# A change to a kernel

A Trainium2 kernel in Tile. Each change is traced through the code before it is run; then its result is given, and at the end why.

## The inputs

From the reference program:

~~~python
D_MODEL = 1024
BATCH = 1
SEQ = 128
DEPTH = 2
DEC_BATCH = 1
DEC_SEQ = 256
PAST_LEN = 128
GRID_W = 64
N_HEADS = 8
QK_NOPE = 64
QK_ROPE = 32
V_HEAD = 64
Q_LORA = 384
KV_LORA = 256
AXIS_ROPE = QK_ROPE // 2
ROPE_THETA = 10000.0
Q_BLOCK = 128
W_CONF = D_MODEL // 4
CONF_K = 31
W_SC = D_MODEL // 4
SC_K = 3
W_FN = D_MODEL // 4
FN_GROUPS = 4
FN_GROUP_W = W_FN // FN_GROUPS
N_BRANCH = 4
FF_HIDDEN = ((8 * D_MODEL // 3 + 255) // 256) * 256
EPS = 1e-6
OFF_QA = 0
OFF_KVA = OFF_QA + Q_LORA
OFF_CONF = OFF_KVA + KV_LORA + QK_ROPE
OFF_SC = OFF_CONF + 2 * W_CONF
OFF_FN = OFF_SC + 3 * W_SC
OFF_GATE = OFF_FN + W_FN
IN_COLS = OFF_GATE + N_BRANCH * D_MODEL
kernel_name = 'hybrid_mla_conv_fourier_diffusion_step'
_drawn_inputs = setup_inputs
def setup_inputs(seed: int = 0) -> dict:
    key = jax.random.key(seed)
    ks = iter(jax.random.split(key, 40))
    def nrm(shape, scale):
        return jax.random.normal(next(ks), shape, jnp.float32) * scale
    def gain(shape):
        return 1.0 + nrm(shape, 0.02)
    d = D_MODEL
    return {
        'x_prompt': nrm((BATCH, SEQ, d), 1.0),
        'x_sample': nrm((DEC_BATCH, DEC_SEQ, d), 1.0),
        'cache_ckv': nrm((DEC_BATCH, DEPTH, PAST_LEN, KV_LORA), 1.0),
        'cache_krope': nrm((DEC_BATCH, DEPTH, PAST_LEN, QK_ROPE), 1.0),
        'c': nrm((DEC_BATCH, d), 1.0),
        'c_ctx': nrm((d,), 1.0),
        'w_ada': nrm((DEPTH, d, 6 * d), 0.5 * d ** -0.5),
        'b_ada': nrm((DEPTH, 6 * d), 0.01),
        'g_norm1': gain((DEPTH, d)),
        'g_norm2': gain((DEPTH, d)),
        'w_in': nrm((DEPTH, d, IN_COLS), d ** -0.5),
        'g_qa': gain((DEPTH, Q_LORA)),
        'w_qb': nrm((DEPTH, Q_LORA, N_HEADS * (QK_NOPE + QK_ROPE)), Q_LORA ** -0.5),
        'g_kva': gain((DEPTH, KV_LORA)),
        'w_kvb': nrm((DEPTH, KV_LORA, N_HEADS * (QK_NOPE + V_HEAD)), KV_LORA ** -0.5),
        'w_o_mla': nrm((DEPTH, N_HEADS * V_HEAD, d), (N_HEADS * V_HEAD) ** -0.5),
        'w_conf_dw': nrm((DEPTH, CONF_K, W_CONF), CONF_K ** -0.5),
        'b_conf_dw': nrm((DEPTH, W_CONF), 0.01),
        'g_conf_ln': gain((DEPTH, W_CONF)),
        'b_conf_ln': nrm((DEPTH, W_CONF), 0.01),
        'w_conf_pw': nrm((DEPTH, W_CONF, d), W_CONF ** -0.5),
        'w_sc_conv': nrm((DEPTH, SC_K, W_SC), SC_K ** -0.5),
        'w_sc_out': nrm((DEPTH, W_SC, d), W_SC ** -0.5),
        'w_fn': nrm((DEPTH, W_FN, d), W_FN ** -0.5),
        'w_out': nrm((DEPTH, d, d), d ** -0.5),
        'w_ffn_gate': nrm((DEPTH, d, FF_HIDDEN), d ** -0.5),
        'w_ffn_up': nrm((DEPTH, d, FF_HIDDEN), d ** -0.5),
        'w_ffn_down': nrm((DEPTH, FF_HIDDEN, d), FF_HIDDEN ** -0.5),
        'g_final': gain((d,)),
    }
def setup_inputs(seed=0):
    import zlib
    import numpy as np
    out = dict(_drawn_inputs(seed))
    spreads = {}
    factors = {'cache_ckv': 5.12,
     'cache_krope': 8.0,
     'b_ada': 3.076,
     'g_norm1': 2.845,
     'g_norm2': 6.742,
     'g_qa': 8.0,
     'g_kva': 7.691,
     'b_conf_dw': 23.988,
     'g_conf_ln': 53.297,
     'b_conf_ln': 182.823,
     'g_final': 20.052}
    for name, (base, spread) in spreads.items():
        noise = np.random.default_rng([zlib.crc32(name.encode()), seed]).standard_normal(out[name].shape)
        drawn = base * np.exp(spread * noise) if base else spread * noise
        out[name] = __import__('jax').numpy.asarray(drawn.astype(out[name].dtype))
    for name, factor in factors.items():
        out[name] = (out[name] * factor).astype(out[name].dtype)
    return out
~~~

## The kernel

This version passes the check below. Parts that the changes do not touch are left out, as marked.

~~~python
from collections import deque
from contextlib import ExitStack
import numpy as np
import concourse.bass as bass
import concourse.tile as tile
from concourse import mybir
from concourse._compat import with_exitstack
from concourse.masks import make_identity
F32 = mybir.dt.float32
F32R = mybir.dt.float32r
AF = mybir.ActivationFunctionType
ALU = mybir.AluOpType
AX = mybir.AxisListType
D = 1024
DEPTH = 2
TP = 128
TS = 256
TT = TP + TS
NH = 8
FF = 2816
EPS = 1e-6
THIRDS = ((0, 7), (7, 14), (14, 22))
ADA_GAP = 2
PE_MODS = ((0, 2), (0, 4), (0, 3), (0, 5), (1, 5))
ROW_MODS = ((1, 1), (1, 0), (1, 2), (1, 4), (1, 3))
ROW_RATE = 0.78
FIRST_PREP = (((0, 1), (1, 0), (1, 1)), ((0, 2), (1, 2), (1, 3), (1, 4)), ((0, 3), (1, 5), (1, 6), (1, 7)),
              ((0, 4), (0, 5)), ((0, 6),), ((0, 7),))
N_RAW = 7
N_SPLIT = 3
AHEAD = 2
GATE_BUDGET = 1.8
BRANCHES = ((3, "w_fn", 2, 1), (2, "w_sc_out", 2, 0), (0, "w_o_mla", 4, 5), (1, "w_conf_pw", 2, 3))
N_R = 30
N_F = 24
PP = slice(0, TP)
SS = slice(TP, TT)
def _rope_perm():
    d = np.arange(32)
    return np.where(d % 16 < 8, d + 8, d - 8)
def _first_cols():
    raw = 640 + np.arange(32)
    tiles = [t * 128 + np.arange(128) for t in range(5)]
    return tiles + [np.concatenate([raw, raw, raw, raw[_rope_perm()]])]
def _layer_blocks(l):
    ar = np.arange(128)
    out = []
    def win(c0):
        return c0 + ar
    def tile8(tag, w, cols):
        for k in range(8):
            out.append((tag, w, l, k, cols))
    def k_outer(tag, tiles):
        for k in range(6):
            for w, cols in tiles:
                out.append((tag, w, l, k, cols))
        for w, cols in tiles:
            for k in (6, 7):
                out.append((tag, w, l, k, cols))
# ... lines 60 to 64 left out
    for t in range(2):
        tile8("fn", "w_in", win(1952 + t * 128))
    for h in range(NH):
        rope = h * 96 + 64 + np.arange(32)
# ... lines 69 to 89 left out
    for a, b in THIRDS:
        for t in range(max(a, 3), b):
            tile8("gu", "w_ffn_gate", win(t * 128))
            tile8("gu", "w_ffn_up", win(t * 128))
        for o in range(8):
            for k in range(a, b):
                out.append(("dn", "w_ffn_down", l, k, win(o * 128)))
    return out
def _plan():
    items = [("a", 0, 1, k) for k in range(8)]
    first = deque(("a", 0, 0, k) for k in range(8))
    bias = deque(("b", k) for k in range(8))
    ada = deque(("a", l, p, k) for l, p in PE_MODS for k in range(8))
    rows = deque(("d", l, p, t) for l, p in ROW_MODS for t in range(8))
    n_rows = len(rows)
    n = 0
    for l in range(DEPTH):
        blocks = _layer_blocks(l)
        n_m = sum(b[0] in ("gu", "dn") for b in blocks) // 8 + 6
        n0 = len(blocks) // 8 - n_m
        for i in range(0, len(blocks), 8):
            items.append(("m", blocks[i:i + 8]))
            n += 1
            j = i // 8 - n0 - 5
            if n <= 5:
                items += [first.popleft() for _ in range((0, 0, 1, 2, 2, 3)[n])]
            elif bias:
                items += [bias.popleft(), bias.popleft()]
            elif l == 0 and j > 0:
                while rows and n_rows - len(rows) < j * ROW_RATE:
                    items.append(rows.popleft())
            elif n % ADA_GAP == 0 and ada:
                items.append(ada.popleft())
    assert not ada and not rows
    return items
class _Slots:
    def __init__(self, pool, n, shape, dt, name):
        self.free = deque(pool.tile(shape, dt, name=f"{name}{i}") for i in range(n))
    def get(self):
        return self.free.popleft()
    def put(self, *ts):
        self.free.extend(ts)
class _Stream:
    def __init__(self, nc, ws, plan, raw_p, split_p, on_ada, before_chunk, mid_chunk):
        self.nc, self.ws, self.items = nc, ws, plan
        self.raw_p, self.split_p = raw_p, split_p
        self.on_ada, self.before_chunk, self.mid_chunk = on_ada, before_chunk, mid_chunk
        self.mains = [i for i, it in enumerate(plan) if it[0] == "m"]
        self.pos = 0
        self.m = 0
        self.n_split = 0
        self.n_dma = 0
        self.raw = {}
        self.halves = {}
        self.cur = None
        self.b = 8
        self.extra = {}
        self.issued = {}
        self.mid_done = True
    def _first_unread(self):
        i = self.pos
        limit = self.mains[self.n_split] if self.n_split < len(self.mains) else len(self.items)
        while i < len(self.items) and self.items[i][0] == "m" and i < limit:
            i += 1
        return i
    def load(self):
        top = min(self._first_unread() + N_RAW, len(self.items))
        while self.n_dma < top:
            i = self.n_dma
            n = 768 if self.items[i][0] == "b" else 1024
            t = self.raw_p.tile([128, 1024], F32, name="raw")
            self.nc.sync.dma_start(out=t[:, 0:n], in_=self.ws[i][:, 0:n])
            self.raw[i] = t
            self.issued[i] = self.m
            self.n_dma += 1
            if i in self.extra:
                self.extra.pop(i)()
    def _hi(self):
        i = self.mains[self.n_split]
        self.load()
        r = self.raw[i]
        hi = self.split_p.tile([128, 1024], F32R, name="whi")
        self.nc.scalar.copy(hi, r)
        self.halves[i] = [hi]
    def _split(self):
        i = self.mains[self.n_split]
        if i not in self.halves:
            self._hi()
        hi, r = self.halves[i][0], self.raw.pop(i)
        lo = self.split_p.tile([128, 1024], F32R, name="wlo")
        self.nc.vector.tensor_tensor(out=lo, in0=r, in1=hi.bitcast(F32), op=ALU.subtract)
        self.halves[i].append(lo)
        self.n_split += 1
    def hi_first(self):
        self._hi()
    def lo_first(self):
        self._split()
    def used(self):
        if self.b >= 4 and not self.mid_done:
            self.mid_done = True
            self.mid_chunk()
        if self.b < 8 or self.m < 4 or self.n_split == len(self.mains):
            return
        i = self.mains[self.n_split]
        self.load()
        if i in self.raw and self.issued[i] < self.m - 1 and i not in self.halves and self.n_split < self.m + AHEAD + 1:
            self._hi()
    def adas(self):
        while self.pos < len(self.items) and self.items[self.pos][0] != "m":
            self.load()
            self.on_ada(self.items[self.pos], self.raw.pop(self.pos))
            self.pos += 1
    def chunk(self):
        if not self.mid_done:
            self.mid_chunk()
        self.mid_done = False
        self.adas()
        self.before_chunk()
        while self.n_split < min(self.m + min(AHEAD, self.m) + 1, len(self.mains)):
            self.load()
            i = self.mains[self.n_split]
            if i not in self.raw or (self.n_split > self.m + 1 and i not in self.halves and self.issued[i] == self.m):
                break
            self._split()
        self.load()
        self.cur = self.halves.pop(self.pos)
        self.blocks = self.items[self.pos][1]
        self.pos += 1
        self.m += 1
        self.b = 0
    def block(self, tag, width=1):
        if self.b == 8:
            self.chunk()
        b = self.b
        assert self.blocks[b][0] == tag, (self.blocks[b][:4], tag)
        self.b += width
        return tuple(t[:, b * 128:(b + width) * 128] for t in self.cur)
class _Tasks:
    def __init__(self):
        self.q = deque()
        self.turn = 0
        self.last = 0
    def add(self, fn, cost=1.0, delay=1, name=None):
        self.q.append((fn, cost, delay, name))
    def first(self, fn, cost=1.0):
        self.q.appendleft((fn, cost, 0, None))
    def run(self, budget):
        self.turn += 1
        fresh = True
        while self.q and self.turn >= self.last + self.q[0][2] and (fresh or self.q[0][1] <= budget):
            fn, cost, _, _ = self.q.popleft()
            fn()
            budget -= cost
            fresh = False
            self.last = self.turn
        return budget
    def until(self, name):
        while any(t[3] == name for t in self.q):
            self.q.popleft()[0]()
        self.last = self.turn
@with_exitstack
def kernel_body(ctx: ExitStack, tc: tile.TileContext, ws, xin, vec, cv, cc, kr, tab_d, dft_d,
# ... lines 252 to 255 left out
    const = ctx.enter_context(tc.tile_pool(name="const", bufs=1))
    raw_p = ctx.enter_context(tc.tile_pool(name="raw_p", bufs=N_RAW))
    split_p = ctx.enter_context(tc.tile_pool(name="split_p", bufs=N_SPLIT))
    act_p = ctx.enter_context(tc.tile_pool(name="act_p", bufs=1))
    soft_p = ctx.enter_context(tc.tile_pool(name="soft_p", bufs=2))
    small = ctx.enter_context(tc.tile_pool(name="small", bufs=8))
    tr_p = ctx.enter_context(tc.tile_pool(name="tr_p", bufs=1))
    rt_p = ctx.enter_context(tc.tile_pool(name="rt_p", bufs=1))
    ps_acc = ctx.enter_context(tc.tile_pool(name="ps_acc", bufs=3, space=bass.MemoryType.PSUM))
    ps_s = ctx.enter_context(tc.tile_pool(name="ps_s", bufs=2, space=bass.MemoryType.PSUM))
    ps_t = ctx.enter_context(tc.tile_pool(name="ps_t", bufs=2, space=bass.MemoryType.PSUM))
    ps_a = ctx.enter_context(tc.tile_pool(name="ps_a", bufs=1, space=bass.MemoryType.PSUM))
    F = _Slots(act_p, N_F, [128, 400], F32, "f")
    R = _Slots(act_p, N_R, [128, 386], F32R, "r")
    x = const.tile([128, 8, TT], F32, name="x")
    vecs = const.tile([128, vec.shape[1]], F32, name="vecs")
    tab = const.tile([128, TS], F32, name="tab")
    dft = const.tile([128, 1536], F32, name="dft")
    ident = const.tile([128, 128], F32, name="ident")
    ones = {n: const.tile([128, 128], F32, name=f"ones{n}") for n in (1024, 384, 256)}
    eps = const.tile([128, 1], F32, name="eps")
    silu_c = const.tile([128, 8, 32], F32, name="silu_c")
    c_tmp = const.tile([128, 2, 8, 2], F32, name="c_tmp")
    mod = const.tile([128, DEPTH, 6, 8, 2], F32, name="mod")
    bias0 = const.tile([128, 6, 2], F32, name="bias0")
    gqa_s = const.tile([128, DEPTH, 3], F32, name="gqa_s")
    dw_h = const.tile([128, DEPTH, 2, 31], F32, name="dw_h")
    ln_h = const.tile([128, 2, DEPTH, 2], F32, name="ln_h")
    kT = const.tile([128, NH, 512], F32, name="kT")
    v_sb = const.tile([128, 4, 512], F32, name="v_sb")
    c_row = kT[:, 0:4, :].rearrange("p a b -> p (a b)")
    junk = v_sb.rearrange("p a b -> p (a b)")
    cpad = [const.tile([128, 429], F32, name=f"cpad{i}") for i in range(2)]
    spad = [const.tile([128, 387], F32, name=f"spad{i}") for i in range(2)]
    def vv(name, *shape):
        o, n = V0[name]
        a = vecs[:, o:o + n]
        if len(shape) == 2:
            return a.rearrange("p (a b) -> p a b", a=shape[0])
        if len(shape) == 3:
            return a.rearrange("p (a b c) -> p a b c", a=shape[0], b=shape[1])
        return a
    b_ada = vv("b_ada", DEPTH, 6, 8)
    g_norm = {1: vv("g_norm1", DEPTH, 8), 2: vv("g_norm2", DEPTH, 8)}
    g_qa = vv("g_qa", DEPTH, 3)
    g_kva = vv("g_kva", DEPTH, 2)
# ... lines 302 to 307 left out
    c_in = vv("c", 8, 2)
    dve, act, pe, pool = nc.vector, nc.scalar, nc.tensor, nc.gpsimd
    AT = slice(0, TT)
    HALVES = ((PP, 0), (SS, 1))
    def mm(out, lhsT, rhs, start=True, stop=True):
        pe.matmul(out, lhsT=lhsT, rhs=rhs, start=start, stop=stop)
    def mm3(out, w, m, start, stop, n=AT):
        mm(out, w[0], m[0][:, n], start, False)
        mm(out, w[0], m[1][:, n], False, False)
        mm(out, w[1], m[0][:, n], False, stop)
    def tt(out, a, b, op):
        dve.tensor_tensor(out=out, in0=a, in1=b, op=op)
    def ts(out, a, s, op):
        dve.tensor_scalar(out=out, in0=a, scalar1=s, scalar2=None, op0=op)
    def stt(out, a, s, b, op0, op1):
        dve.scalar_tensor_tensor(out=out, in0=a, scalar=s, in1=b, op0=op0, op1=op1)
    def actf(out, a, func, **k):
        act.activation(out=out, in_=a, func=func, **k)
    def tables(name):
        act.preload_act_table_set(name)
    def new_acc():
        return ps_acc.tile([128, 512], F32, name="acc")
    def new_s():
        return ps_s.tile([128, 512], F32, name="sps")
    def new_t():
        return ps_t.tile([128, 512], F32, name="tps")
    def sub_hi(src, hi, lo, n=AT):
        tt(lo[:, n], src, hi[:, n].bitcast(F32), ALU.subtract)
    def split(src, n=AT):
        hi, lo = R.get(), R.get()
        act.copy(hi[:, n], src)
        sub_hi(src, hi, lo, n)
        return hi, lo
    held = []
    def hold(*fns):
        old, held[:] = list(held), fns
        for fn in old:
            fn()
    def split_hi(src, n=AT):
        hi, lo = R.get(), R.get()
        act.copy(hi[:, n], src)
        return (hi, lo), lambda: sub_hi(src, hi, lo, n)
    urgent, tasks, slow = _Tasks(), _Tasks(), _Tasks()
    budget = [2.0]
    attn_at, attn_slot = {}, [0]
    ada_ps = [None]
    sh_pad = [None]
    def on_ada(item, raw):
        k = item[-1]
        if item[0] == "d":
            on_row(item, raw)
            return
        if k == 0:
            ada_ps[0] = ps_a.tile([128, 512], F32, name="adaps")
        ps = ada_ps[0]
        n = 192 if item[0] == "b" else 256
        lhsT = sh_pad[0][:, 32 * k:32 * k + 32] if item[0] == "b" else silu_c[:, k, :]
        for j in range(4):
            mm(ps[32 * j:32 * j + 32, 0:n], lhsT, raw[:, n * j:n * j + n], k == 0, k == 7)
        if k == 7:
            if item[0] == "b":
                F.put(sh_pad[0])
            urgent.add(lambda: ada_end(item, ps), 0.5, 0)
    def c_rows():
        nc.sync.dma_start(out=c_row, in_=cv[:, :].rearrange("r d -> (r d)").partition_broadcast(128))
    def c_rows_tanh():
        actf(junk, c_row, AF.Tanh, scale=0.5)
    def c_rows_silu(r):
        z = c_row[:, r * D:(r + 1) * D]
        stt(z, junk[:, r * D:(r + 1) * D], 1.0, z, ALU.add, ALU.mult)
    def on_row(item, raw):
        _, l, p, t = item
        for r in range(2):
            dve.scalar_tensor_tensor(out=junk[:, 0:D], in0=raw, scalar=0.5, in1=c_row[:, r * D:(r + 1) * D],
                                     op0=ALU.mult, op1=ALU.mult, accum_out=mod[:, l, p, t, r:r + 1])
        if t == 7:
            m = mod[:, l, p]
            tt(m, m, b_ada[:, l, p, :, None].to_broadcast([128, 8, 2]), ALU.add)
            mod_end(l, p, m)
    def mod_end(l, p, m):
        if p in (1, 4):
            g = g_norm[1 if p == 1 else 2][:, l, :, None].to_broadcast([128, 8, 2])
            stt(m, m, 1.0, g, ALU.add, ALU.mult)
        elif p == 2:
            ts(m, m, 0.5, ALU.mult)
    def ada_end(item, ps):
        tr = tr_p.tile([128, 256], F32, name="tr")
        if item[0] == "b":
            dve.transpose(out=tr[:, 0:192], in_=ps[:, 0:192])
            dve.tensor_copy(bias0, tr[:, 0:192].rearrange("p (t c) -> p t c", c=32)[:, :, 0:2])
            return
        _, l, p, _ = item
        dve.transpose(out=tr, in_=ps[:, 0:256])
        m = mod[:, l, p]
        tt(m, tr.rearrange("p (t c) -> p t c", c=32)[:, :, 0:2],
           b_ada[:, l, p, :, None].to_broadcast([128, 8, 2]), ALU.add)
        mod_end(l, p, m)
        if p == 0 and l == 0:
            t = F.get()
            sh_pad[0] = t
            dve.memset(t[:, 0:256], 0.0)
            dve.tensor_copy(t[:, 0:256].rearrange("p (k c) -> p k c", c=32)[:, :, 0:2], m)
    def before_chunk():
        urgent.run(9.0)
        for fn in attn_at.get((attn_slot[0], "pe"), ()):
            fn()
    def mid_chunk():
        for fn in attn_at.get((attn_slot[0], "use"), ()):
            fn()
        attn_slot[0] += 1
        slow.run(max(tasks.run(budget[0]), 0.0))
    st = _Stream(nc, ws, plan, raw_p, split_p, on_ada, before_chunk, mid_chunk)
    def proj(tag, hs, out):
        n = len(hs)
        for k in range(n):
            mm3(out, st.block(tag), hs[k], k == 0, k == n - 1)
            st.used()
    def add_sq(src, acc):
        sq = F.get()
        actf(sq[:, AT], src, AF.Square)
        if acc is None:
            return sq
        tt(acc[:, AT], acc[:, AT], sq[:, AT], ALU.add)
        F.put(sq)
        return acc
    def rstd_a(acc, n, ps, start=True):
        mm(ps[:, AT], ones[n], acc[:, AT], start)
        F.put(acc)
        y, a = F.get(), F.get()
        actf(a[:, AT], ps[:, AT], AF.Ln, bias=eps[:, 0:1])
        actf(y[:, AT], a[:, AT], AF.Exp, scale=-0.5)
        return y, a, ps
    def rstd_b(s):
        y, a, ps = s
        tt(a[:, AT], y[:, AT], y[:, AT], ALU.mult)
        stt(a[:, AT], ps[:, AT], EPS, a[:, AT], ALU.add, ALU.mult)
        dve.tensor_scalar(out=a[:, AT], in0=a[:, AT], scalar1=-0.5, scalar2=1.5, op0=ALU.mult, op1=ALU.add)
        tt(y[:, AT], y[:, AT], a[:, AT], ALU.mult)
        F.put(a)
        return y
    norm = {}
    tail_ps = new_t()
    def mods(l, which):
        return (mod[:, l, 1], mod[:, l, 0]) if which == 1 else (mod[:, l, 4], mod[:, l, 3])
    def scale_x(o, src, dst, A):
        for n, j in HALVES:
            ts(dst[:, n], src[:, n], A[:, o, j:j + 1], ALU.mult)
    def x_done(o, l, which):
        xv = x[:, o, :]
        if o == 0:
            tables("natural_log_exp_and_others")
        if which is None:
            xa = F.get()
            ts(xa[:, AT], xv, g_fin[:, o:o + 1], ALU.mult)
            norm["xa", o] = xa
            if o == 7:
                mm(tail_ps[:, AT], ones[1024], norm["ss"][:, AT], True, False)
                norm["ss"] = None
            norm["ss"] = add_sq(xv, norm.get("ss"))
            return
        A, B = mods(l, which)
        xa = F.get()
        scale_x(o, xv, xa, A)
        (hi, lo), low = split_hi(xa[:, AT])
        pool.tensor_copy(hi[:, TT:TT + 2], B[:, o, :])
        pool.tensor_tensor(out=lo[:, TT:TT + 2], in0=B[:, o, :], in1=hi[:, TT:TT + 2].bitcast(F32),
                           op=ALU.subtract)
        norm["xa", o] = xa
        norm["xs", o] = (hi, lo)
        sq = F.get()
        actf(sq[:, AT], xv, AF.Square)
        def add():
            if o == 0:
                norm["ss"] = sq
            else:
                tt(norm["ss"][:, AT], norm["ss"][:, AT], sq[:, AT], ALU.add)
                F.put(sq)
        hold(low, add)
        if o == 7:
            hold()
    def make_h(k, B):
        t = norm.pop(("xa", k))
        hi, lo = R.get(), R.get()
        for n, j in HALVES:
            actf(hi[:, n], t[:, n], AF.Identity, bias=B[:, k, j:j + 1])
            stt(lo[:, n], t[:, n], B[:, k, j:j + 1], hi[:, n].bitcast(F32), ALU.add, ALU.subtract)
        F.put(t)
        return hi, lo
    def k_outer(l, which, evac, plain=False):
        ps = [new_acc() for _ in range(3)] + [new_s() for _ in range(2)] + [new_t()]
        w2 = AT if plain else slice(0, TT + 2)
        B = mods(l, which)[1]
        h = []
        rstd = None
        def finish(i):
            t = norm["xa", i]
            tt(t[:, AT], t[:, AT], rstd[:, AT], ALU.mult)
        for k in range(6):
            for t in range(6):
                mm3(ps[t][:, w2], st.block("ko"), norm["xs", k], k == 0, False, w2)
                st.used()
                if plain and t == 0:
                    for fn, i in FIRST_PREP[k]:
                        (prep, square)[fn](i)
            R.put(*norm.pop(("xs", k)))
            if k == (3 if plain else 0):
                state = rstd_a(norm.pop("ss"), 1024, new_t())
            elif k == (4 if plain else 1):
                rstd = rstd_b(state)
            elif k == (5 if plain else 2):
                for i in range(8):
                    finish(i)
            elif k > 2 and not plain:
                h += [make_h(len(h) + i, B) for i in range(2)]
        for t in range(6):
            for k in (6, 7):
                mm3(ps[t][:, w2], st.block("ko"), norm["xs", k], False, k == 7, w2)
                st.used()
            if t == 2 and plain:
                h += [make_h(i, B) for i in range(8)]
            evac(t, ps[t], rstd)
            if t < 2 and not plain:
                h += [make_h(len(h) + i, B) for i in range(1)]
        for k in (6, 7):
            R.put(*norm.pop(("xs", k)))
        F.put(rstd)
        return h
    def bias_of(ps):
        b = small.tile([128, 2], F32, name="bias")
        dve.tensor_copy(b, ps[:, TT:TT + 2])
        return b
    ctx_in = {}
    def load_ctx(l):
        nc.sync.dma_start(out=kT[64:96, :, TP:2 * TP], in_=kr[l][:, None, :].to_broadcast([32, NH, TP]))
        ctx_in[l] = F.get()
        nc.sync.dma_start(out=ctx_in[l][:, 0:256], in_=cc[l])
    def start():
        act.dma_start(out=vecs, in_=vec)
        def load_x(a, b):
            for k in range(a, b):
                nc.sync.dma_start(out=x[:, k, :], in_=xin[:, k, :])
        def consts():
            load_ctx(0)
            nc.sync.dma_start(out=tab[64:128, :], in_=tab_d)
            nc.sync.dma_start(out=dft, in_=dft_d)
        st.extra[8] = lambda: load_x(0, 4)
        st.extra[9] = lambda: load_x(4, 8)
        st.extra[30] = consts
        dve.memset(silu_c, 0.0)
        dve.memset(eps, EPS)
        for n, t in ones.items():
            dve.memset(t, 1.0 / n)
        make_identity(nc, ident)
        for t in cpad + spad:
            pool.memset(t, 0.0)
        z, th = c_tmp[:, 0], c_tmp[:, 1]
        ts(z, c_in, 0.5, ALU.mult)
        actf(th, z, AF.Tanh)
        stt(silu_c[:, :, 0:2], th, 1.0, z, ALU.add, ALU.mult)
        tables("natural_log_exp_and_others")
        ts(gqa_s, g_qa, float(96.0 ** -0.5), ALU.mult)
        ts(dw_h, w_dw, 0.5, ALU.mult)
        ts(ln_h[:, 0], g_ln, 0.5, ALU.mult)
        ts(ln_h[:, 1], b_ln, 0.5, ALU.mult)
        st.adas()
        st.hi_first()
        urgent.run(9.0)
        st.lo_first()
        prep(0)
    def prep(o):
        t = F.get()
        for n, j in HALVES:
            actf(t[:, n], x[:, o, n], AF.Copy, scale=mod[:, 0, 1, o, j:j + 1])
        norm["xs", o] = split(t[:, AT])
        norm["xa", o] = t
    def square(o):
        sq = F.get()
        actf(sq[:, AT], x[:, o, :], AF.Square)
        if o == 0:
            norm["ss"] = sq
        else:
            acc = norm["ss"]
            pool.tensor_tensor(out=acc[:, AT], in0=acc[:, AT], in1=sq[:, AT], op=ALU.add)
            F.put(sq)
    def mixers(l):
        if l:
            load_ctx(l)
        lat = {}
        lat_b = [bias0[:, t] for t in range(6)] if l == 0 else []
        def add_bias(t, b):
            for n, j in HALVES:
                actf(lat[t][:, n], lat[t][:, n], AF.Identity, bias=b[:, j:j + 1])
        def evac_first(t, ps, rstd):
            u = F.get()
            lat[t] = u
            tt(u[:, AT], ps[:, AT], rstd[:, AT], ALU.mult)
            if l:
                lat_b.append(bias_of(ps))
        h = k_outer(l, 1, evac_first, plain=l == 0)
        nrm = {}
        qn, ckv_s, ckv_pc = [], [], []
        def lat_bias():
            for t in range(6):
                add_bias(t, lat_b[t])
        def lat_sq():
            for key, ks in (("q", (0, 1, 2)), ("c", (3, 4))):
                for k in ks:
                    nrm[key] = add_sq(lat[k][:, AT], nrm.get(key))
        def lat_rstd_a():
            tables("natural_log_exp_and_others")
            nrm["q"] = rstd_a(nrm["q"], 384, new_t())
            nrm["c"] = rstd_a(nrm["c"], 256, new_t())
        def lat_rstd_b():
            for key in "qc":
                nrm[key] = rstd_b(nrm[key])
        def lat_scale():
            for k in range(5):
                u = lat[k]
                g, r = (gqa_s[:, l, k:k + 1], nrm["q"]) if k < 3 else (g_kva[:, l, k - 3:k - 2], nrm["c"])
                stt(u[:, AT], u[:, AT], g, r[:, AT], ALU.mult, ALU.mult)
            F.put(nrm["q"], nrm["c"])
            for k in range(2):
                pool.dma_start(out=out_ckv[l][:, k, :], in_=lat[3 + k][:, PP])
            for k in range(3):
                hi = R.get()
                act.copy(hi[:, AT], lat[k][:, AT])
                qn.append((hi, R.get()))
            for k in range(2):
                u = lat[3 + k]
                hi, lo = R.get(), R.get()
                act.copy(hi[:, 0:TS], u[:, SS])
                ckv_s.append((hi, lo))
                hi, lo = R.get(), R.get()
                act.copy(hi[:, 0:TP], u[:, PP])
                act.copy(hi[:, TP:2 * TP], ctx_in[l][:, k * TP:(k + 1) * TP])
                ckv_pc.append((hi, lo))
        def lat_lo():
            for k in range(3):
                sub_hi(lat[k][:, AT], *qn[k])
            for k in range(2):
                u = lat[3 + k]
                sub_hi(u[:, SS], *ckv_s[k], slice(0, TS))
                sub_hi(u[:, PP], *ckv_pc[k], slice(0, TP))
                sub_hi(ctx_in[l][:, k * TP:(k + 1) * TP], *ckv_pc[k], slice(TP, 2 * TP))
            F.put(ctx_in[l], *(lat[k] for k in range(5)))
        def key_rope():
            u = lat[5]
            act.copy(kT[64:96, 0, PP], u[64:96, PP])
            rt = rt_p.tile([128, TS], F32, name="rt")
            tt(rt[64:96, :], u[96:128, SS], tab[96:128, :], ALU.mult)
            tt(kT[64:96, 0, 256:512], u[64:96, SS], tab[64:96, :], ALU.mult)
            tt(kT[64:96, 0, 256:512], kT[64:96, 0, 256:512], rt[64:96, :], ALU.add)
            F.put(u)
            pool.dma_start(out=out_kr[l], in_=kT[64:96, 0, PP])
        def key_rope_all():
            act.copy(kT[64:96, 1:NH, PP], kT[64:96, 0:1, PP].to_broadcast([32, NH - 1, TP]))
            act.copy(kT[64:96, 1:NH, 256:512], kT[64:96, 0:1, 256:512].to_broadcast([32, NH - 1, TS]))
        def lat_tasks():
            tasks.add(lat_bias, 0.0)
            tasks.add(lat_sq, 1.5, 0)
            tasks.add(key_rope, 1.1, 1)
            tasks.add(lat_rstd_a, 0.0, 1)
            tasks.add(lat_rstd_b, 3.3)
            tasks.add(lat_scale, 2.4, 0)
            tasks.add(lat_lo, 2.8)
            tasks.add(key_rope_all, 0.0, 1, "lat")
# ... lines 674 to 690 left out
        def tap(i, j):
            if j == 0:
                co.append(F.get())
            o = co[i]
            if j == 0:
                dve.tensor_scalar(out=o[:, 0:399], in0=cpad[i][:, 0:399], scalar1=dw_h[:, l, i, 0:1],
                                  scalar2=b_dw[:, l, i:i + 1], op0=ALU.mult, op1=ALU.add)
            else:
                stt(o[:, 0:399], cpad[i][:, j:j + 399], dw_h[:, l, i, j:j + 1], o[:, 0:399],
                    ALU.mult, ALU.add)
# ... lines 701 to 718 left out
        def sc_conv(i):
            s = F.get()
            ts(s[:, 0:385], spad[i][:, 0:385], w_sc[:, l, i, 0:1], ALU.mult)
            for j in (1, 2):
                stt(s[:, 0:385], spad[i][:, j:j + 385], w_sc[:, l, i, j:j + 1], s[:, 0:385],
                    ALU.mult, ALU.add)
            g = gb[i]
            tt(g[:, PP], g[:, PP], s[:, 0:128], ALU.mult)
            tt(g[:, SS], g[:, SS], s[:, 129:385], ALU.mult)
            F.put(s)
        def sc_split(i):
            c_in2.append(split(gb[i][:, AT]))
            F.put(gb[i])
        for i in range(2):
            tasks.add(lambda i=i: sc_conv(i), 1.9, 0)
        fn, d_f, d_in = [], [], []
# ... lines 735 to 755 left out
        def four2(i):
            ps = new_acc()
            a = four[0, i]
            mm(ps[:, PP], a[:, 0:128], dft[:, 1280:1408], True, False)
            mm(ps[:, PP], a[:, 128:256], dft[:, 1408:1536], False, True)
            for t in range(2):
                a = four[1 + t, i]
                mm(ps[:, SS], a[:, 0:128], dft[:, 256 + 256 * t:512 + 256 * t], t == 0, False)
                mm(ps[:, SS], a[:, 128:256], dft[:, 768 + 256 * t:1024 + 256 * t], False, t == 1)
            F.put(*(four[t, i] for t in range(3)))
            four["ps"] = ps
        def four3():
            t = F.get()
            act.copy(t[:, AT], four["ps"][:, AT])
            d_f.append(t)
        def d_split(i):
            d_in.append(split(d_f[i][:, AT]))
            F.put(d_f[i])
# ... lines 774 to 784 left out
        def ln_mean():
            ln["ps"] = ps = new_acc()
            for n, c in ((PP, 0), (SS, 143)):
                for i in range(2):
                    mm(ps[:, n], ones[256], co[i][:, c:c + n.stop - n.start], i == 0, i == 1)
        def ln_center():
            ps = ln["ps"]
            for i in range(2):
                z = F.get()
                tt(z[:, PP], co[i][:, 0:128], ps[:, PP], ALU.subtract)
                tt(z[:, SS], co[i][:, 143:399], ps[:, SS], ALU.subtract)
                F.put(co[i])
                ln[i] = z
        def ln_sq():
            for i in range(2):
                ln["ss"] = add_sq(ln[i][:, AT], ln.get("ss"))
        def ln_rstd_a():
            tables("natural_log_exp_and_others")
            ln["r"] = rstd_a(ln["ss"], 256, new_acc())
            tables("exp_and_others")
# ... lines 805 to 816 left out
        def ln_silu():
            for i in range(2):
                z, t = ln[i], ln["t", i]
                stt(z[:, AT], t[:, AT], 1.0, z[:, AT], ALU.add, ALU.mult)
                F.put(t)
                b_in.append(split(z[:, AT]))
                F.put(z)
# ... lines 824 to 826 left out
        for hd in range(NH):
# ... lines 828 to 832 left out
            rt = rt_p.tile([128, TS], F32, name="rt")
# ... lines 834 to 850 left out
        def scores(hd):
            q = qT[hd]
            ps = [new_s() for _ in range(2)]
            for b in range(2):
                mm(ps[b][:, AT], q[0:96, 128 + 128 * b:256 + 128 * b], kT[0:96, hd, 128:512])
            mm(ps[0][:, TT:512], q[0:96, PP], kT[0:96, hd, PP])
            heads[hd] = ps
        def parts(ps):
            return ((ps[0][:, AT], 0, 384), (ps[1][:, AT], 384, 768), (ps[0][:, TT:512], 768, 896))
        def exps(hd):
            ps = heads[hd]
            mx = small.tile([128, 3], F32, name="mx")
            sm = small.tile([128, 3], F32, name="sm")
            for j, (s, _, _) in enumerate(parts(ps)):
                dve.tensor_reduce(out=mx[:, j:j + 1], in_=s, axis=AX.X, op=ALU.max, negate=True)
            p = soft_p.tile([128, 896], F32, name="p")
            for j, (s, a, b) in enumerate(parts(ps)):
                actf(p[:, a:b], s, AF.Exp, bias=mx[:, j:j + 1], accum_out=sm[:, j:j + 1])
            heads[hd] = (p, sm, ps)
        def shares(hd):
            p, sm, ps = heads[hd]
            dve.reciprocal(out=sm, in_=sm)
            for j, (_, a, b) in enumerate(parts(ps)):
                actf(p[:, a:b], p[:, a:b], AF.Copy, scale=sm[:, j:j + 1])
            heads[hd] = [p, None, None]
        def turn(hd):
            p = heads[hd][0]
            ps = [new_t() for _ in range(2)]
            for j in range(2):
                cols = (256, 640, 768) if j else (0, 384, 128, 512)
                for i, c in enumerate(cols):
                    pe.transpose(ps[j][:, i * 128:(i + 1) * 128], p[:, c:c + 128], ident)
            heads[hd][2] = ps
        def turned(hd):
            pT = soft_p.tile([128, 896], F32, name="pT")
            for j in range(2):
                n = 384 if j else 512
                act.copy(pT[:, 512 * j:512 * j + n], heads[hd][2][j][:, 0:n])
            heads[hd][1] = pT
# ... lines 890 to 902 left out
        def valued(pr):
            o_in[pr] = split(o_in[pr][:, AT])
            F.put(qT[2 * pr], qT[2 * pr + 1])
        attn_at.clear()
        attn_slot[0] = 0
        def at(slot, kind, fn, *a):
            attn_at.setdefault((slot, kind), []).append(lambda: fn(*a))
        for p in range(4):
# ... lines 911 to 947 left out
        def gate():
            ps = new_acc()
            proj("gate", h, ps[:, AT])
            t = F.get()
            actf(t[:, AT], ps[:, AT], AF.Tanh, scale=0.5)
            return t
        merged = []
        for (br, _, _, lag), name, src in zip(BRANCHES, "dcab", (d_in, c_in2, o_in, b_in)):
# ... lines 956 to 992 left out
        for o in range(8):
            ps = new_acc()
            proj("wo", merged, ps[:, AT])
            if o == 7:
                for t in merged:
                    R.put(*t)
            x_update(o, ps, mod[:, l, 2])
            x_done(o, l, 2)
    def x_update(o, ps, g):
        for n, j in HALVES:
            stt(x[:, o, n], ps[:, n], g[:, o, j:j + 1], x[:, o, n], ALU.mult, ALU.add)
    def ffn(l):
        hid = {}
        first = {}
        def evac_gu(t, ps, rstd):
            b = bias_of(ps)
            u = F.get()
            tt(u[:, AT], ps[:, AT], rstd[:, AT], ALU.mult)
            first[t] = (u, b)
            if t % 2 == 0:
                for n, j in HALVES:
                    actf(u[:, n], u[:, n], AF.Silu, bias=b[:, j:j + 1])
        def first_mul(i):
            s, (u, b) = first[2 * i][0], first[2 * i + 1]
            for n, j in HALVES:
                stt(u[:, n], u[:, n], b[:, j:j + 1], s[:, n], ALU.add, ALU.mult)
            F.put(s)
        def first_split(i):
            u = first[2 * i + 1][0]
            hid[i] = split(u[:, AT])
            F.put(u)
        h = k_outer(l, 2, evac_gu)
        budget[0] = 2.0
        for i in range(3):
            tasks.add(lambda i=i: first_mul(i), 0.7)
            tasks.add(lambda i=i: first_split(i), 0.5, 0, "hid")
        for n_third, (a, b) in enumerate(THIRDS):
            for t in range(max(a, 3), b):
# ... lines 1031 to 1035 left out
                proj("gu", h, ps[:, AT])
                tt(s[:, AT], s[:, AT], ps[:, AT], ALU.mult)
                if t == 21:
                    for r in h:
                        R.put(*r)
                hid[t], low = split_hi(s[:, AT])
                hold(low, lambda s=s: F.put(s))
            tasks.until("hid")
            hold()
            for o in range(8):
                ps = new_acc()
                for k in range(a, b):
                    mm3(ps[:, AT], st.block("dn"), hid[k], k == a, k == b - 1)
                    st.used()
                if o == 7:
                    for k in range(a, b):
                        R.put(*hid.pop(k))
                x_update(o, ps, mod[:, l, 5])
                if n_third == 2:
                    x_done(o, l + 1, 1 if l + 1 < DEPTH else None)
    with tc.manual_schedule():
        st.load()
        start()
        for l in range(DEPTH):
            mixers(l)
            ffn(l)
        rstd = rstd_b(rstd_a(norm.pop("ss"), 1024, tail_ps, False))
        for o in range(8):
            xa = norm["xa", o]
            tt(xa[:, AT], xa[:, AT], rstd[:, AT], ALU.mult)
            (nc.sync if o % 2 else nc.scalar).dma_start(out=out_x[:, o, :], in_=xa[:, AT])
def _vec_layout():
    sizes = [("c", 16), ("b_ada", DEPTH * 48), ("g_norm1", DEPTH * 8), ("g_norm2", DEPTH * 8),
             ("g_qa", DEPTH * 3), ("g_kva", DEPTH * 2), ("w_conf_dw", DEPTH * 62), ("b_conf_dw", DEPTH * 2),
             ("g_conf_ln", DEPTH * 2), ("b_conf_ln", DEPTH * 2), ("w_sc_conv", DEPTH * 6), ("g_final", 8)]
    out, o = {}, 0
    for n, s in sizes:
        out[n] = (o, s)
        o += s
    return out
def _tables():
    inv = (np.float32(10000.0) ** (-np.arange(0, 16, 2, dtype=np.float32) / np.float32(16))).astype(np.float32)
    pos = np.arange(TS)
    d = np.arange(32)
    p = np.where(d[:, None] < 16, pos[None] // 64, pos[None] % 64).astype(np.float32)
    ang = (p * inv[d % 8][:, None]).astype(np.float32)
    sign = np.where(d % 16 < 8, -1.0, 1.0)[:, None]
    tab = np.concatenate([np.cos(ang), sign * np.sin(ang)]).astype(np.float32)
    def cs(n):
        i = np.arange(n)
        a = 2 * np.pi * ((i[:, None] * i[None]) % n) / n
        return np.cos(a) / np.sqrt(n), np.sin(a) / np.sqrt(n)
    c64, s64 = (np.kron(np.eye(2), m) for m in cs(64))
# ... lines 1089 to 1091 left out
    return tab, dft.astype(np.float32)
def _layout(inp):
    a = {k: np.asarray(v) for k, v in inp.items()}
    ws = []
    for it in _plan():
        if it[0] == "b":
            w = a["w_in"][0][it[1] * 128:(it[1] + 1) * 128][:, np.concatenate(_first_cols())]
            w = w.reshape(128, 6, 4, 32).transpose(0, 2, 1, 3).reshape(128, 768)
            ws.append(np.concatenate([w, w[:, 0:256]], axis=1))
        elif it[0] == "d":
            _, l, p, t = it
            ws.append(a["w_ada"][l][:, p * D + t * 128:p * D + (t + 1) * 128].T)
        elif it[0] == "a":
            _, l, p, k = it
            w = a["w_ada"][l][k * 128:(k + 1) * 128, p * D:(p + 1) * D]
            ws.append(w.reshape(128, 8, 4, 32).transpose(0, 2, 1, 3).reshape(128, 1024))
        else:
            ws.append(np.concatenate([a[w][l][k * 128:(k + 1) * 128][:, cols] for _, w, l, k, cols in it[1]],
                                     axis=1))
    ws = np.ascontiguousarray(np.stack(ws))
    def feat(m):
        m = m.reshape(m.shape[:-1] + (m.shape[-1] // 128, 128))
        return np.moveaxis(m, -1, 0)
    xt = np.concatenate([a["x_prompt"][0], a["x_sample"][0]], axis=0)
# ... lines 1116 to 1120 left out
    }
    for n in ("b_ada", "g_norm1", "g_norm2", "g_qa", "g_kva", "b_conf_dw", "g_conf_ln", "b_conf_ln", "g_final"):
        vecs[n] = feat(a[n])
    vec = np.ascontiguousarray(np.concatenate([vecs[n].reshape(128, -1) for n in _vec_layout()], axis=1))
    cc = np.ascontiguousarray(feat(a["cache_ckv"][0]).transpose(1, 0, 3, 2).reshape(DEPTH, 128, 256))
    kr = np.ascontiguousarray(a["cache_krope"][0].transpose(0, 2, 1))
    tab, dft = _tables()
    cv = np.ascontiguousarray(np.stack([a["c_ctx"], a["c"][0]]))
    return {"ws": ws, "xin": xin, "vec": vec, "cv": cv, "cc": cc, "kr": kr, "tab": tab, "dft": dft}
_OUTS = [(128, 8, TT), (DEPTH, 128, 2, TP), (DEPTH, 32, TP)]
def kernel(**inputs):
# ... lines 1132 to 1136 left out
    for name, a in _layout(inputs).items():
        arrays[f"in_{name}"] = a
        args.append(nc.dram_tensor(f"in_{name}", a.shape, mybir.dt.from_np(a.dtype), kind="ExternalInput").ap())
    for i, shape in enumerate(_OUTS):
        args.append(nc.dram_tensor(f"out_{i}", shape, F32, kind="ExternalOutput").ap())
# ... lines 1142 to 1144 left out
    ox, ockv, okr = (r.results[0][f"out_{i}"] for i in range(3))
    y = np.ascontiguousarray(ox.transpose(2, 1, 0).reshape(TT, D))
    ckv = np.ascontiguousarray(ockv.transpose(0, 3, 2, 1).reshape(DEPTH, TP, 256))
    krope = np.ascontiguousarray(okr.transpose(0, 2, 1))
    return y[None, :TP], y[None, TP:], ckv[None], krope[None]
~~~

## The check

Each version is built for the chip and then run in the instruction-level simulator with its race detector on. The run must end, and the outputs must be finite and agree with the reference within bounds. A version can fail by a data race, a semaphore race, a deadlock, NaN or inf, wrong values, a read of memory that it has not written, or a refusal by the build. The simulator fills memory that was never written with NaN and refuses most reads of bytes that still belong to an earlier tile. Tile gives a tile its slot at its first write; tiles of one tag take their slots in the order in which the code first writes them, while other ready work may be reordered; a deadlock over slots is found when the kernel is built. The race detector takes semaphore waits and drains, with what follows from them, as order. Queue order serves between TensorE's matmuls and transposes, except in the row-tile case below; on another engine it does not order a compute instruction's write after an earlier compute instruction's read, whatever the distance. It also counts as data races, when nothing orders them, two engines on one PSUM bank and 32-partition quadrant, reads included; two matmuls from different row tiles of one tiling mode into one bank and quadrant; and two Pool instructions in which different Q7 cores both read or both write the same 16 partitions, the cores being counted from each operand's start partition. A wait on an engine's compute instruction covers its earlier compute instructions. Most reads of SBUF or PSUM bytes last written under another tensor's name are refused, padding included.

## Change 1, to the kernel above

~~~diff
--- before.py
+++ after.py
@@ -24,8 +24,8 @@
 PE_MODS = ((0, 2), (0, 4), (0, 3), (0, 5), (1, 5))
 ROW_MODS = ((1, 1), (1, 0), (1, 2), (1, 4), (1, 3))
 ROW_RATE = 0.78
-FIRST_PREP = (((0, 1), (1, 0), (1, 1)), ((0, 2), (1, 2), (1, 3), (1, 4)), ((0, 3), (1, 5), (1, 6), (1, 7)),
-              ((0, 4), (0, 5)), ((0, 6),), ((0, 7),))
+FIRST_PREP = ("p1 w p2", "s0 s1 p3", "w s2 s3", "p4 w s4 p5 s5", "s6 s7 p6 w", "p7 w")
+FIRST_ADA = (2, 1, 1, 1, 0, 0)
 N_RAW = 7
 N_SPLIT = 3
 AHEAD = 2
@@ -96,7 +96,8 @@
                 out.append(("dn", "w_ffn_down", l, k, win(o * 128)))
     return out
 def _plan():
-    items = [("a", 0, 1, k) for k in range(8)]
+    items = [("h", 0, k) for k in range(4)]
+    half = deque(("h", 1, k) for k in range(4))
     first = deque(("a", 0, 0, k) for k in range(8))
     bias = deque(("b", k) for k in range(8))
     ada = deque(("a", l, p, k) for l, p in PE_MODS for k in range(8))
@@ -111,8 +112,10 @@
             items.append(("m", blocks[i:i + 8]))
             n += 1
             j = i // 8 - n0 - 5
-            if n <= 5:
-                items += [first.popleft() for _ in range((0, 0, 1, 2, 2, 3)[n])]
+            if n <= 3:
+                items += [half.popleft() for _ in range((0, 0, 2, 2)[n])]
+            if n <= 6:
+                items += [first.popleft() for _ in range((0, 0, 0, 0, 1, 2, 5)[n])]
             elif bias:
                 items += [bias.popleft(), bias.popleft()]
             elif l == 0 and j > 0:
@@ -158,7 +161,8 @@
             i = self.n_dma
             n = 768 if self.items[i][0] == "b" else 1024
             t = self.raw_p.tile([128, 1024], F32, name="raw")
-            self.nc.sync.dma_start(out=t[:, 0:n], in_=self.ws[i][:, 0:n])
+            for c in ((0, 512), (512, 1024)) if i == self.mains[0] else ((0, n),):
+                self.nc.sync.dma_start(out=t[:, c[0]:c[1]], in_=self.ws[i][:, c[0]:c[1]])
             self.raw[i] = t
             self.issued[i] = self.m
             self.n_dma += 1
@@ -180,22 +184,32 @@
         self.nc.vector.tensor_tensor(out=lo, in0=r, in1=hi.bitcast(F32), op=ALU.subtract)
         self.halves[i].append(lo)
         self.n_split += 1
-    def hi_first(self):
-        self._hi()
-    def lo_first(self):
+    def split_next(self):
+        self.load()
         self._split()
+    def split_first(self):
+        r = self.raw.pop(self.mains[0])
+        hi, lo = (self.split_p.tile([128, 1024], F32R, name=n) for n in ("whi", "wlo"))
+        self.halves[self.mains[0]] = [hi, lo]
+        self.n_split = 1
+        for n in (slice(0, 512), slice(512, 1024)):
+            self.nc.scalar.copy(hi[:, n], r[:, n])
+            yield
+            self.nc.vector.tensor_tensor(out=lo[:, n], in0=r[:, n], in1=hi[:, n].bitcast(F32), op=ALU.subtract)
+            yield
     def used(self):
         if self.b >= 4 and not self.mid_done:
             self.mid_done = True
             self.mid_chunk()
-        if self.b < 8 or self.m < 4 or self.n_split == len(self.mains):
+        if self.b < 8 or self.m < 7 or self.n_split == len(self.mains):
             return
         i = self.mains[self.n_split]
         self.load()
         if i in self.raw and self.issued[i] < self.m - 1 and i not in self.halves and self.n_split < self.m + AHEAD + 1:
             self._hi()
-    def adas(self):
-        while self.pos < len(self.items) and self.items[self.pos][0] != "m":
+    def adas(self, most=99):
+        while most and self.pos < len(self.items) and self.items[self.pos][0] != "m":
+            most -= 1
             self.load()
             self.on_ada(self.items[self.pos], self.raw.pop(self.pos))
             self.pos += 1
@@ -205,7 +219,7 @@
         self.mid_done = False
         self.adas()
         self.before_chunk()
-        while self.n_split < min(self.m + min(AHEAD, self.m) + 1, len(self.mains)):
+        while self.n_split < min(self.m + (AHEAD if self.m > 5 else 0) + 1, len(self.mains)):
             self.load()
             i = self.mains[self.n_split]
             if i not in self.raw or (self.n_split > self.m + 1 and i not in self.halves and self.issued[i] == self.m):
@@ -360,6 +374,14 @@
         if k == 0:
             ada_ps[0] = ps_a.tile([128, 512], F32, name="adaps")
         ps = ada_ps[0]
+        if item[0] == "h":
+            for e in range(2):
+                for j in range(4):
+                    mm(ps[32 * j:32 * j + 32, 0:128], silu_c[:, 2 * k + e, :],
+                       raw[:, 512 * e + 128 * j:512 * e + 128 * j + 128], k + e == 0, 2 * k + e == 7)
+            if k == 3:
+                urgent.add(lambda: ada_end(item, ps), 0.5, 0)
+            return
         n = 192 if item[0] == "b" else 256
         lhsT = sh_pad[0][:, 32 * k:32 * k + 32] if item[0] == "b" else silu_c[:, k, :]
         for j in range(4):
@@ -384,9 +406,9 @@
             m = mod[:, l, p]
             tt(m, m, b_ada[:, l, p, :, None].to_broadcast([128, 8, 2]), ALU.add)
             mod_end(l, p, m)
-    def mod_end(l, p, m):
+    def mod_end(l, p, m, t=slice(0, 8)):
         if p in (1, 4):
-            g = g_norm[1 if p == 1 else 2][:, l, :, None].to_broadcast([128, 8, 2])
+            g = g_norm[1 if p == 1 else 2][:, l, t, None].to_broadcast([128, t.stop - t.start, 2])
             stt(m, m, 1.0, g, ALU.add, ALU.mult)
         elif p == 2:
             ts(m, m, 0.5, ALU.mult)
@@ -395,6 +417,14 @@
         if item[0] == "b":
             dve.transpose(out=tr[:, 0:192], in_=ps[:, 0:192])
             dve.tensor_copy(bias0, tr[:, 0:192].rearrange("p (t c) -> p t c", c=32)[:, :, 0:2])
+            return
+        if item[0] == "h":
+            t = slice(4 * item[1], 4 * item[1] + 4)
+            dve.transpose(out=tr[:, 0:128], in_=ps[:, 0:128])
+            m = mod[:, 0, 1, t]
+            tt(m, tr[:, 0:128].rearrange("p (t c) -> p t c", c=32)[:, :, 0:2],
+               b_ada[:, 0, 1, t, None].to_broadcast([128, 4, 2]), ALU.add)
+            mod_end(0, 1, m, t)
             return
         _, l, p, _ = item
         dve.transpose(out=tr, in_=ps[:, 0:256])
@@ -507,14 +537,16 @@
                 mm3(ps[t][:, w2], st.block("ko"), norm["xs", k], k == 0, False, w2)
                 st.used()
                 if plain and t == 0:
-                    for fn, i in FIRST_PREP[k]:
-                        (prep, square)[fn](i)
+                    first_prep(k)
             R.put(*norm.pop(("xs", k)))
-            if k == (3 if plain else 0):
+            if plain and k == 2:
+                st.adas()
+                urgent.run(9.0)
+            if k == (4 if plain else 0):
                 state = rstd_a(norm.pop("ss"), 1024, new_t())
-            elif k == (4 if plain else 1):
+            elif k == (5 if plain else 1):
                 rstd = rstd_b(state)
-            elif k == (5 if plain else 2):
+            elif k == 2 and not plain:
                 for i in range(8):
                     finish(i)
             elif k > 2 and not plain:
@@ -523,9 +555,17 @@
             for k in (6, 7):
                 mm3(ps[t][:, w2], st.block("ko"), norm["xs", k], False, k == 7, w2)
                 st.used()
-            if t == 2 and plain:
-                h += [make_h(i, B) for i in range(8)]
             evac(t, ps[t], rstd)
+            if plain:
+                st.adas(FIRST_ADA[t])
+                if t == 0:
+                    for i in range(8):
+                        finish(i)
+                elif t == 3:
+                    urgent.run(9.0)
+                    h += [make_h(i, B) for i in range(8)]
+                elif t == 4:
+                    st.split_next()
             if t < 2 and not plain:
                 h += [make_h(len(h) + i, B) for i in range(1)]
         for k in (6, 7):
@@ -550,8 +590,8 @@
             load_ctx(0)
             nc.sync.dma_start(out=tab[64:128, :], in_=tab_d)
             nc.sync.dma_start(out=dft, in_=dft_d)
-        st.extra[8] = lambda: load_x(0, 4)
-        st.extra[9] = lambda: load_x(4, 8)
+        for i, a, b in ((3, 0, 1), (4, 1, 2), (5, 2, 4), (10, 4, 5), (11, 5, 8)):
+            st.extra[i] = lambda a=a, b=b: load_x(a, b)
         st.extra[30] = consts
         dve.memset(silu_c, 0.0)
         dve.memset(eps, EPS)
@@ -570,10 +610,22 @@
         ts(ln_h[:, 0], g_ln, 0.5, ALU.mult)
         ts(ln_h[:, 1], b_ln, 0.5, ALU.mult)
         st.adas()
-        st.hi_first()
+        st.load()
+        w = st.split_first()
+        next(w)
         urgent.run(9.0)
-        st.lo_first()
-        prep(0)
+        t = F.get()
+        scale_x(0, x[:, 0, :], t, mod[:, 0, 1])
+        norm["xs", 0] = split(t[:, AT])
+        norm["xa", 0] = t
+        for _ in w:
+            pass
+    def first_prep(k):
+        for fn in FIRST_PREP[k].split():
+            if fn == "w":
+                st.split_next()
+            else:
+                (prep if fn[0] == "p" else square)(int(fn[1]))
     def prep(o):
         t = F.get()
         for n, j in HALVES:
@@ -1098,6 +1150,9 @@
             w = a["w_in"][0][it[1] * 128:(it[1] + 1) * 128][:, np.concatenate(_first_cols())]
             w = w.reshape(128, 6, 4, 32).transpose(0, 2, 1, 3).reshape(128, 768)
             ws.append(np.concatenate([w, w[:, 0:256]], axis=1))
+        elif it[0] == "h":
+            w = a["w_ada"][0][it[2] * 256:(it[2] + 1) * 256, D + it[1] * 512:D + (it[1] + 1) * 512]
+            ws.append(w.reshape(2, 128, 4, 4, 32).transpose(1, 0, 3, 2, 4).reshape(128, 1024))
         elif it[0] == "d":
             _, l, p, t = it
             ws.append(a["w_ada"][l][:, p * D + t * 128:p * D + (t + 1) * 128].T)
~~~

### Trace

1. Hunks in order.
- Constants: `FIRST_PREP` becomes strings and `FIRST_ADA = (2, 1, 1, 1, 0, 0)` is new.
- `_plan`: the eight leading `a` items become four `h` items. Four more `h` items and the `first` items move.
- `load`: the first main item arrives in two DMAs into one `raw` tile.
- `split_next` and `split_first` are added, touching tags `whi` and `wlo`, 3 slots each.
- `used`, `chunk`: thresholds 7 and 5 delay the automatic splits. `adas(most)` gains a limit.
- `on_ada`, `mod_end`, `ada_end`: an `h` branch on the `adaps` bank, `tr` and half of `mod[:, 0, 1]`.
- `k_outer`: squares, rstd, finish, adas and make_h move in the plain pass.
- `start`: x is loaded by `st.extra` 3, 4, 5, 10, 11. The first split is interleaved with the scaling of x tile 0.
- `_layout`: an `h` weight layout.

2. Plan by hand. Items 0 to 3 are h(0,0..3).
- n=1 gives item 4 = m0.
- n=2 gives 5 = m1, then 6, 7 = h(1,0..1).
- n=3 gives 8 = m2, then 9, 10 = h(1,2..3).
- n=4 gives 11 = m3, then 12 = a(0,0,k=0).
- n=5 gives 13 = m4, then 14, 15 = k=1, 2.
- n=6 gives 16 = m5, then 17 to 21 = k=3..7.
- n=7 gives 22 = m6, then two bias items.

The counts are 4 half items and 1+2+5 = 8 first items, so no deque underflows.

3. The `h` weights. `_layout` takes 256 rows as (e=2, 128) and 512 columns as (t=4, j=4, 32), transposed to (128, e, j, t, 32). The offset is 512e + 128j + 32t, which is what `raw[:, 512 * e + 128 * j:...]` reads. The stationary operand `silu_c[:, 2 * k + e, :]` matches rows 128(2k+e). Start holds only at k=e=0 and stop at k=3, e=1. Each j writes its own quadrant, `32 * j`, so one `first_mm` does not clear another's bits; the Trainium skill's PSUM page gives the zero region as bank by quadrant. Transposing 32x32 blocks gives column 32t+c, read with c=0:2. Shapes [128,4,2] agree in `tt` and `mod_end`. This hunk is sound.

4. Is the second half of `mod[:, 0, 1]` ready for `prep(4)`? Chunk c begins at block 8c. Chunk 2 begins at block 16 (k=2, t=4), and its `adas` consumes items 6 and 7. After k=2, `st.adas()` consumes 9 and 10 and `urgent.run(9.0)` runs `ada_end`. `prep(4)` comes at k=3. The order in the code is right for these bytes.

5. Weight splits. `split_first` makes m0's halves. The `w` entries make m1 at k=0, m2 at k=2, m3 at k=3, m4 at k=4 and m5 at k=5. The chunks need m1 at block 8, m2 at 16, m3 at 24 (k=4, t=0), m4 at 32 (k=5, t=2) and m5 at 40. In k=4, `first_prep` runs after block 24, so m4 is split before block 32. In k=5 it runs after block 30, so m5 is split before block 40. At most two or three halves are alive against three slots. No slot cycle appears here.

6. Do the x loads fire? The main block reads:
`with tc.manual_schedule():`
`    st.load()`
`    start()`
The first `st.load()` has pos=0 and n_split=0. `_first_unread` sees `items[0][0]` = "h" and returns 0, so top = 0 + 7 = 7. The loop issues items 0 to 6. For each it tests `if i in self.extra:`, while `self.extra = {}` since `__init__`. After it, `n_dma` = 7.

7. Only then does `start()` run `for i, a, b in ((3, 0, 1), (4, 1, 2), (5, 2, 4), ...): st.extra[i] = ...`. `load` only tests i = `self.n_dma`, from 7 upward, so keys 3, 4 and 5 are never popped. The former keys 8 and 9 lay beyond the first seven items. Keys 10 and 11 still do: they load x tiles 4 and then 5 to 7. Thus `load_x(0,1)`, `load_x(1,2)` and `load_x(2,4)` never emit a DMA.

8. Does anything else write `x[:, 0:4, :]`? `xin` is read only in `load_x` in the printed lines. `x_update` writes x, but it reads the same x element as its addend and runs after the whole first layer mixer. The other printed uses (`prep`, `square`, `scale_x`, `x_done`) read.

9. Where is the first read? In `start`, `st.adas()` consumes items 0 to 3, its loads reaching item 9. The following `st.load()` has pos=4 and `limit` = 4, so top = 11: item 10 is issued and `load_x(4, 5)` fires. The tile x therefore has a written part and a slot. Then `scale_x(0, x[:, 0, :], t, mod[:, 0, 1])` reads x tile 0 on the Vector engine, and no instruction has written those bytes. The failure is in place before the first weight matmul. The simulator holds NaN in those bytes.

10. Is `mod[:, 0, 0]` ready for `make_h` in the tail? Chunk 4, at block 32, consumes item 12. The tail uses blocks 36, 37 for t=0, 38, 39 for t=1 and 40, 41 for t=2. After t=0, `st.adas(2)` takes 14 and 15, and pos is 16. After t=1, `items[16]` is "m", so nothing is taken. Block 40 in t=2 starts chunk 5 and pos becomes 17; `adas(1)` takes 17. After t=3, `adas(1)` takes 18, which is k=4.

11. At t=3, `urgent.run(9.0)` has no `ada_end` queued for this group, because that needs k == 7, item 21. `make_h(i, B)` then reads `B = mod[:, 0, 0]`, which `ada_end` writes only after chunk 6 consumes items 19 to 21. This is a second read of never-written bytes, later than the first and of the same kind.

12. Remaining places. Squares run s0 to s7 in order and finish at k=4, before `rstd_a` at k == 4. `finish` runs after all seven `prep` calls and after `rstd_b` at k=5. `split_first` writes hi before lo for each 512-column half, and both DMA halves cover the raw tile. Nothing here comes earlier than step 9.

13. Weighing. The missed extras are certain on every schedule, since emission order is fixed by the Python code, and they are met in `start`. The unready shift in step 11 is also certain but later. The first cause is the read of x tile 0 that no DMA filled. The forecast is a read of memory that was never written.

Verdict before the run: it reads memory that it has not written, or goes out of bounds (chance of passing: 2 in 100).

### Result

The version read memory that it had not written, or went out of bounds.

~~~text
RuntimeError: Attempt to read data for sbuf tensor x_145 (id: 60) accessed memory that's uninitialized
~~~

## Trying a fix

Steps 6, 7 and 9 explain the refused x_145 read. Registration must precede issue of items 3 to 5. Step 11 needs items 19 to 21 before make_h. Bias now finishes at chunk 10, formerly 9, likely endangering lat_bias; three per gap restores that.

~~~diff
--- before.py
+++ after.py
@@ -26,5 +26,5 @@
 ROW_RATE = 0.78
 FIRST_PREP = ("p1 w p2", "s0 s1 p3", "w s2 s3", "p4 w s4 p5 s5", "s6 s7 p6 w", "p7 w")
-FIRST_ADA = (2, 1, 1, 1, 0, 0)
+FIRST_ADA = (2, 1, 1, 4, 0, 0)
 N_RAW = 7
 N_SPLIT = 3
@@ -118,5 +118,5 @@
                 items += [first.popleft() for _ in range((0, 0, 0, 0, 1, 2, 5)[n])]
             elif bias:
-                items += [bias.popleft(), bias.popleft()]
+                items += [bias.popleft() for _ in range(min(3, len(bias)))]
             elif l == 0 and j > 0:
                 while rows and n_rows - len(rows) < j * ROW_RATE:
@@ -594,4 +594,5 @@
             st.extra[i] = lambda a=a, b=b: load_x(a, b)
         st.extra[30] = consts
+        st.load()
         dve.memset(silu_c, 0.0)
         dve.memset(eps, EPS)
@@ -1107,5 +1108,4 @@
                     x_done(o, l + 1, 1 if l + 1 < DEPTH else None)
     with tc.manual_schedule():
-        st.load()
         start()
         for l in range(DEPTH):
~~~

All eight x tiles now have a DMA before their first read, and the quota of four consumes items 18 to 21 before the urgent run and make_h. The raw loader still keeps seven items, and main 6 stays loadable for its early split. Bias finishes before chunk 9 as in the passing kernel. The left-out task calls and the extra matmuls keep some risk, but the counted dependencies close, so passing is likely. Chance of passing: 82 in 100.

The patched version passed the check.

The run confirms the repair: the x loads are registered in time, and the quota of four readies the shift before `make_h`. The patch cures the fault and keeps the change; it was not run on a chip. The faster bias rule was never tested alone: `lat_bias` is queued in `lat_tasks`, whose call is in left-out lines, so its danger was a guess and the rule is not proven necessary.

## Why change 1 failed

The deciding rule comes from the code: `load` looks up a key only as it issues that item, so an extra runs only if it is registered earlier. Before the change, keys 8 and 9 lay past the first prefetch.

The second rule is that `urgent.run` can only run an `ada_end` already queued, and the one for the shift is queued at k == 7. Before the change, the shift's last items followed the fifth main item, and chunk 5 consumed them, at block 40, before `make_h` at t == 2.

A chip would be harmed too, since half of the input x would be whatever SBUF held (not run).

The trace in hindsight. Steps 6, 7 and 9 decided it.

Step 8 is false in "runs after the whole first layer mixer": `x_update` is first called inside `mixers`, in its closing `wo` loop. Step 9 is false in "before the first weight matmul": the four `h` items have already multiplied `w_ada` blocks in `st.adas()`; the main-item matmuls do come later.

The second fault in steps 10 and 11 recounts correctly. The first run stopped before it, so it was never seen by itself. The patched version does not have it, because all eight items are consumed before that `urgent.run(9.0)`.

To carry over. When a change moves callbacks to lower item numbers, count how many items the first prefetch issues and check that each key among those items is registered before that prefetch runs; a later key only has to be registered before its own item is issued.
